# A change to a kernel

A Trainium2 kernel in Tile. Each change is traced through the code before it is run; then its result is given, and at the end why.

## The inputs

From the reference program:

~~~python
D_MODEL = 2048
BATCH = 1
SEQ = 256
DEPTH = 2
CHUNK = 64
PE_DIM = 256
EPS = 1e-6
RNN_WIDTH = 2048
RNN_BLOCKS = 16
RNN_BLOCK = 128
CONV_WIDTH = 4
LRU_C = 8.0
ATT_HEADS = 16
HEAD_DIM = 128
KV_HEADS = 4
ATT_WIDTH = 2048
KV_WIDTH = 512
IDX_HEADS = 16
IDX_DIM = 64
TOPK_MAX = 256
Q_BLOCK = 128
N_BUCKETS = 32
MAX_DISTANCE = 128
SG_CHUNK = 128
SG_GROUPS = 16
SG_GROUP = 128
SG_WIDTH = 2048
EVEN_SPLITS = (RNN_WIDTH, RNN_WIDTH, ATT_WIDTH, KV_WIDTH, KV_WIDTH, ATT_WIDTH, IDX_HEADS * IDX_DIM, IDX_DIM, IDX_HEADS)
EVEN_IN = 2 * RNN_WIDTH + 2 * ATT_WIDTH + 2 * KV_WIDTH + IDX_HEADS * IDX_DIM + IDX_DIM + IDX_HEADS
ODD_IN = 3 * SG_WIDTH
N_EVEN = (DEPTH + 1) // 2
N_ODD = DEPTH // 2
kernel_name = 'hybrid_rglru_dsa_sgu_trunk'
_first_inputs = setup_inputs
~~~

The reference program's inputs, by name, type and shape:

~~~text
x: float32 [1, 256, 2048]
p: float32 [2, 1, 256, 256]
norm_gain: float32 [2, 2048]
rel_bias: float32 [32, 16]
even_w_in: float32 [1, 2048, 10320]
conv_w: float32 [1, 4, 2048]
conv_b: float32 [1, 2048]
lru_w_r: float32 [1, 16, 128, 128]
lru_b_r: float32 [1, 16, 128]
lru_w_i: float32 [1, 16, 128, 128]
lru_b_i: float32 [1, 16, 128]
lru_lambda: float32 [1, 2048]
q_norm: float32 [1, 128]
k_norm: float32 [1, 128]
even_w_out: float32 [1, 4096, 2048]
odd_w_in: float32 [1, 2048, 6144]
sg_ln_g: float32 [1, 2048]
sg_ln_b: float32 [1, 2048]
sg_w_s: float32 [1, 16, 128, 128]
sg_b_s: float32 [1, 16, 128]
odd_w_out: float32 [1, 2048, 2048]
pe_w: float32 [2, 256, 2048]
pe_gate_norm: float32 [2, 2048]
pe_w_gate: float32 [2, 2048, 2048]
~~~

## The kernel

This version passes the check below. Parts that the changes do not touch are left out, as marked.

~~~python
from collections import deque
from contextlib import ExitStack
import concourse.bass as bass
import concourse.tile as tile
from concourse import mybir
from concourse._compat import with_exitstack
import concourse._compat as _compat
def _quiet(msg, *args, **kwargs):
    pass
_compat.warn_once_per_call_stack = _quiet
_compat.log.warn_once_per_call_stack = _quiet
bass.log.warn_once_per_call_stack = _quiet
F32 = mybir.dt.float32
F32R = mybir.dt.float32r
AF = mybir.ActivationFunctionType
OP = mybir.AluOpType
AX = mybir.AxisListType
PSUM = bass.MemoryType.PSUM
DRAM = bass.MemoryType.DRAM
T = 256
D = 2048
KT = 16
PAIRS = 8
H = 16
KV = 4
IH = 16
EPS = 1e-6
IDX_SCALE = (64 ** -0.5) * (16 ** -0.5)
NEG = -1e30
OUT_OF_RANGE = -3.0e38
TAKEN = -3.4e38
TAKEN_ABOVE = -3.39e38
GELU_C = 0.7978845608028654
GELU_A = 0.044715
C_NG = 0
C_PG = 32
C_CW = 64
C_CB = 128
C_BR = 144
C_BI = 160
C_LAM = 176
C_QN = 192
C_KN = 193
C_ALL = 194
N_BUCKET_COLS = 384
PAIRED = ('o',)
LOADS_AHEAD = 5
AHEAD = 3
class Kept(list):
    pass
class Chunk:
    def __init__(self, ap, cols, mm, half=False):
        self.ap, self.cols, self.mm, self.half = ap, cols, mm, half
        self.prev = self.next = self.raw = self.hl = None
        self.spawn = []
    def follows(self, prev):
        self.prev = prev
        if prev is not None:
            prev.next = self
class Trunk:
    def __init__(self, ctx, tc, a):
        self.tc, self.nc, self.a = tc, tc.nc, a
        pool = lambda name, bufs, **k: ctx.enter_context(tc.tile_pool(name=name, bufs=bufs, **k))
        self.const = pool("const", 1)
        self.small = pool("small", 4)
        self.wraw = pool("wraw", 14)
        self.whl = pool("whl", 5)
        self.buf = pool("buf", 52)
        self.ps = pool("ps", 8, space=PSUM)
        self.dram = pool("dram", 1, space=DRAM)
        self.chunks = []
        self.bg = []
        self.n = 0
        self.done = set()
    def name(self, s):
        self.n += 1
        return f"{s}{self.n}"
    def t(self, shape=(128, 512), dt=F32, name="t"):
        return self.buf.tile(list(shape), dt, tag="b", name=self.name(name))
    def sm(self, shape, name="s"):
        return self.small.tile(shape, F32, tag="s" + "x".join(map(str, shape)), name=self.name(name))
    def kept(self, shape, name="c"):
        return self.const.tile(list(shape), F32, name=self.name(name))
    def pa(self, name="pa"):
        return self.ps.tile([128, 512], F32, tag="a", name=self.name(name))
    def pg(self, name="pg"):
        return self.ps.tile([128, 512], F32, tag="a", name=self.name(name))
    def spawn(self, gen, delay=0):
        self.bg.append([delay, gen])
    def advance(self):
        for e in list(self.bg):
            if e[0] > 0:
                e[0] -= 1
                continue
            try:
                step = next(e[1])
                e[0] = (step or 1) - 1
            except StopIteration:
                self.bg.remove(e)
    def until(self, *keys):
        while not all(k in self.done for k in keys):
            yield
    def wl(self):
        i = self.wnext
        self.wnext += 1
        return [self.a["w"][i, :, o:o + 1024] for o in (0, 1024)]
    def issue_load(self, j):
        c = self.chunks[j]
        if c.prev is None:
            c.raw = self.wraw.tile([128, 1024], F32, tag="raw", name=self.name("raw"))
            self.nc.sync.dma_start(c.raw[:, :c.cols], c.ap)
    def issue_split(self, j):
        nc = self.nc
        c = self.chunks[j]
        raw = c.raw[:, :c.cols]
        hi = self.whl.tile([128, 1024], F32R, tag="hi", name=self.name("hi"))
        lo = self.whl.tile([128, 1024], F32R, tag="lo", name=self.name("lo"))
        nc.scalar.activation(hi[:, :c.cols], raw, AF.Copy)
        self.last_lo = nc.vector.tensor_tensor(lo[:, :c.cols], raw, hi[:, :c.cols].bitcast(F32), op=OP.subtract)
        c.hl = (hi, lo)
        if c.next is not None:
            c.next.raw = c.raw
            nc.gpsimd.dma_start(c.raw, c.next.ap, accum_op=OP.add)
    def feed(self, j, ahead=AHEAD):
        while self.next_split < len(self.chunks) and self.next_split <= j + ahead:
            while self.next_load < len(self.chunks) and self.next_load <= self.next_split + LOADS_AHEAD:
                self.issue_load(self.next_load)
                self.next_load += 1
            self.issue_split(self.next_split)
            self.next_split += 1
    def unit(self, aps, acts, post, n=512, nk=KT, bank=None, order=None):
        st = {}
        bank = bank or self.pg
        order = order or list(range(nk // 2))
        def mm(c):
            def f(hi, lo):
                if c == order[0]:
                    st["ps"] = [bank(), bank()]
                xs = acts()
                for t in range(2):
                    ts = slice(t * 128, (t + 1) * 128)
                    ps = st["ps"][t][:, :n]
                    for k in range(2):
# ... lines 144 to 146 left out
                        xh, xl = xh[:, kt % 2, ts], xl[:, kt % 2, ts]
                        self.nc.tensor.matmul(ps, xh, wh, start=(c == order[0] and k == 0), stop=False)
                        self.nc.tensor.matmul(ps, xh, wl, start=False, stop=False)
                        self.last_mm = self.nc.tensor.matmul(ps, xl, wh, start=False, stop=(c == order[-1] and k == 1))
                if c == order[-1]:
                    post(st["ps"])
            return f
        return [Chunk(aps[c], 2 * n, mm(c)) for c in order]
    def wunit(self, acts, post, order=None):
        return self.unit(sum((self.wl() for _ in range(4)), []), acts, post, order=order)
    def put(self, *lists):
        for x in lists:
            self.chunks += x
    def spair(self, p, acts, sums, post, order=(0, 1, 2, 3)):
        nc = self.nc
        blk = lambda b, c: self.a["w7"][p, b, c]
        st = {}
        x = lambda par, t: lambda j, i: acts()[j][i][:, par, t * 128:(t + 1) * 128]
        z = lambda n: lambda j, i: sums()[j][i][:, n]
        def first(b):
            if st.get(b) is None:
                st[b] = self.pg(b)
                return True
            return False
        def mm(b, a, c):
            def f(hi, lo):
                new = first(b)
                for k in range(2):
                    j = 2 * c + k
                    wh, wl = hi[:, k * 512:(k + 1) * 512], lo[:, k * 512:(k + 1) * 512]
                    ah, al = a(j, 0), a(j, 1)
                    nc.tensor.matmul(st[b], ah, wh, start=new and k == 0, stop=False, skip_group_check=True)
                    nc.tensor.matmul(st[b], al, wh, start=False, stop=False, skip_group_check=True)
                    self.last_mm = nc.tensor.matmul(st[b], ah, wl, start=False, stop=(c == order[3] and k == 1),
                                                    skip_group_check=True)
                if c == order[3]:
                    after[b].pop(0)()
            return f
        def z_p1():
            st["p1"] = self.t(name="p1")
            nc.scalar.activation(st["p1"], st["Z"], AF.Copy)
        def z_p2():
            st["c11"] = self.t(name="c11")
            nc.scalar.activation(st["c11"], st["Z"], AF.Copy)
        def v_p5():
            st["c22"] = self.t(name="c22")
            nc.vector.tensor_tensor(st["c22"], st["V"], st["p1"], op=OP.add)
        def u_p6():
            st["c12"] = self.t(name="c12")
            nc.vector.tensor_tensor(st["c12"], st["U"], st["p1"], op=OP.add)
        def v_p3():
            nc.vector.scalar_tensor_tensor(st["c12"], st["V"], -1.0, st["c12"], op0=OP.mult, op1=OP.subtract)
        def u_p7():
            nc.vector.scalar_tensor_tensor(st["c22"], st["U"], -1.0, st["c22"], op0=OP.mult, op1=OP.subtract)
            post[1](Kept([st["c12"], st["c22"]]))
        def u_p4():
            nc.vector.tensor_tensor(st["p1"], st["U"], st["p1"], op=OP.add)
            post[0](Kept([st["c11"], st["p1"]]))
        after = {"Z": [z_p1, z_p2], "V": [v_p5, v_p3], "U": [u_p6, u_p7, u_p4]}
        out, chains = [], {}
        for b, w, chain, a in (("Z", 0, 0, x(0, 0)), ("V", 1, 0, z(1)), ("Z", 2, 1, x(1, 0)), ("U", 3, 0, z(2)),
                               ("V", 3, 2, z(3)), ("U", 1, 2, z(0)), ("U", 2, 0, x(1, 1))):
            for i, c in enumerate(order):
                q = Chunk(blk(w, c), 1024, mm(b, a, c), half=i % 2 == 0)
                q.follows(chains.get((chain, c)))
                chains[chain, c] = q
                out.append(q)
        return out
    def zip(self, cs, pairs, tail=0, extra=((), ())):
        cs, ss = list(cs), []
        for i, p in enumerate(pairs):
            last = i + 1 == len(pairs)
            ss += p[0 if i == 0 else 4:20]
            ss += [None, *extra[0], *p[20:24], *extra[1]] if last and extra[0] else p[20:24]
            ss += ([None] * (2 if extra[1] else 3) if last else pairs[i + 1][:4]) + p[24:]
        n = len(ss) - ss.count(None)
        free = len(cs) - tail - ss.count(None)
        out, due = [], 0
        for q in ss:
            if q is None:
                out.append(cs.pop(0))
                continue
            out.append(q)
            due += free
            if due >= n:
                due -= n
                out.append(cs.pop(0))
        self.chunks += out + cs
    def sums(self, src, g):
        nc = self.nc
# ... lines 237 to 247 left out
    def split(self, src, gain=None, scale=None):
        nc = self.nc
        hi = self.t(src.shape, F32R, "xh")
        lo = self.t(src.shape, F32R, "xl")
        if gain is not None:
            for s in range(2):
                g = gain[:, s:s + 1]
                nc.scalar.activation(hi[:, s], src[:, s], AF.Copy, scale=g)
                nc.vector.scalar_tensor_tensor(lo[:, s], src[:, s], g, hi[:, s].bitcast(F32),
                                               op0=OP.mult, op1=OP.subtract)
        elif scale is not None:
            nc.scalar.activation(hi, src, AF.Copy, scale=scale)
            nc.vector.scalar_tensor_tensor(lo, src, scale, hi.bitcast(F32), op0=OP.mult, op1=OP.subtract)
        else:
            nc.scalar.activation(hi, src, AF.Copy)
            nc.vector.tensor_tensor(lo, src, hi.bitcast(F32), op=OP.subtract)
        return hi, lo
    def fm(self, a0, a1, name="fm"):
        pt = self.pa(name)
        with self.tc.issue_after(self.last_mm.ins):
            for k in range(2):
                for t, x in ((0, a0), (1, a1)):
                    self.nc.tensor.transpose(pt[:, k * T + t * 128:k * T + (t + 1) * 128],
                                             x[:, k * 128:(k + 1) * 128], self.ident)
        return pt.rearrange("p (a b) -> p a b", a=2)
    def rms(self, ss, key):
        nc = self.nc
        m = self.sm([128, 2])
        nc.vector.tensor_reduce(m, ss, axis=AX.X, op=OP.add)
        nc.vector.tensor_scalar(m, m, 1.0 / D, EPS, op0=OP.mult, op1=OP.add)
        r = self.kept([128, 4], "r" + key)
        nc.gpsimd.tensor_tensor(r[:, 0:2], m, self.mhalf[:, 0:2], op=OP.pow)
        nc.gpsimd.tensor_scalar(r[:, 2:4], r[:, 0:2], 0.5, None, op0=OP.mult)
        self.r[key] = r
        self.done.add("r" + key)
    def rt(self, key, t):
        return self.r[key][:, t:t + 1]
    def rth(self, key, t):
        return self.r[key][:, 2 + t:3 + t]
    def consts(self):
        nc, a = self.nc, self.a
        self.cols = self.kept([128, C_ALL], "cols")
        nc.sync.dma_start(self.cols, a["cols"])
        self.ident = self.kept([128, 128], "ident")
        nc.gpsimd.dma_start(self.ident, a["ident"])
        self.mhalf = self.kept([128, 8], "mhalf")
        nc.gpsimd.memset(self.mhalf, -0.5)
        warm = self.kept([128, 8], "warm")
        nc.scalar.activation(warm, self.mhalf, AF.Tanh)
        self.r = {}
    def bias_table(self):
        nc, a = self.nc, self.a
        rel = self.kept([32, H], "rel")
        nc.gpsimd.dma_start(rel, a["rel_bias"])
        oh = self.kept([32, N_BUCKET_COLS], "oh")
        nc.gpsimd.dma_start(oh, a["onehot"])
        yield 4
        ps = self.pa("bt")
        with self.tc.issue_after(self.last_mm.ins):
            nc.tensor.matmul(ps[:H, :N_BUCKET_COLS], rel, oh, start=True, stop=True)
        sb = self.t([H, N_BUCKET_COLS], name="bt")
        nc.scalar.activation(sb, ps[:H, :N_BUCKET_COLS], AF.Copy)
        bd = self.bias_d = self.dram.tile([H, 128, 512], F32, name="bias_d")
        yield
        nc.scalar.dma_start(bass.AP(tensor=bd.tensor, offset=bd.offset, ap=[[128 * 512, H], [513, 128], [1, 383]]),
                            sb[:, None, :383].to_broadcast([H, 128, 383]))
        self.done.add("bias")
    def lru_params(self):
        nc = self.nc
        lam = self.cols[:, C_LAM:C_LAM + 16]
        sm = lambda: self.kept([128, 16], "lp")
        ab, e, w, w2, acc, den = sm(), sm(), sm(), sm(), sm(), sm()
        self.sp2, self.spm4 = sm(), sm()
# ... lines 321 to 341 left out
    def idx_task(self, i, ps):
        nc = self.nc
        cp = lambda o, x: nc.scalar.activation(o, x, AF.Copy)
        if i == 0:
            self.iq = [[self.t(name="iq") for _ in range(2)] for _ in range(2)]
# ... lines 347 to 377 left out
    def iq_task(self, j):
# ... lines 379 to 386 left out
        for step in range(3):
# ... lines 388 to 397 left out
            if step < 2:
                ps = [self.pa("sc") for _ in range(2)]
                for c0, c1, q0 in ((0, 256, 128), (256, 384, 0)):
                    for b in (0, 64):
                        nc.tensor.matmul(ps[b // 64][:, c0:c1], iq[b:b + 64, step, q0:q0 + 128],
                                         self.ik[b:b + 64, 0:c1 - c0], start=True, stop=True)
                for i in range(2):
                    r = self.t([128, 384], name="rl")
                    nc.scalar.activation(r, ps[i][:, :384], AF.Relu)
                    rl.append((2 * step + i, r))
            if step == 1 and j < 3:
                self.spawn(self.iq_task(j + 1))
            yield 2
        if j == 3:
# ... lines 412 to 426 left out
    def evac(self, ps, key, name):
        out = []
        for t in range(2):
            x = ps[t] if isinstance(ps, Kept) else self.t(name=name)
            self.nc.scalar.activation(x, ps[t], AF.Copy, scale=self.rt(key, t))
            out.append(x)
        return out
    def head_sums(self, xs, ss):
        sq = self.t([128, 128], name="sq")
        for t in range(2):
            for h in range(4):
                x = xs[t][:, h * 128:(h + 1) * 128]
                self.nc.vector.scalar_tensor_tensor(sq, x, 1.0, x, op0=OP.mult, op1=OP.mult, accum_out=ss[:, t, h:h + 1])
    def flat(self, x):
        return x.rearrange("p a b -> p (a b)")
    def k_task(self, ps):
# ... lines 443 to 450 left out
        nc.vector.tensor_scalar(rk, ss, 1.0 / 128, EPS, op0=OP.mult, op1=OP.add)
        nc.gpsimd.tensor_tensor(self.flat(rk), self.flat(rk), self.mhalf, op=OP.pow)
        yield
        for t in range(2):
# ... lines 455 to 461 left out
        for p in range(2):
            pt = self.fm(ks[0][:, p * T:(p + 1) * T], ks[1][:, p * T:(p + 1) * T], "kt")
            kt = self.t([128, 2, T], name="kT")
            nc.scalar.activation(kt, pt, AF.Copy, scale=gg[:, 0:1])
            self.kT.append(kt)
        self.done.add("k")
    def v_task(self, ps):
        self.v = self.evac(ps, "x", "v")
        self.done.add("v")
        yield
    def q_task(self, g, ps):
# ... lines 473 to 478 left out
        nc.vector.tensor_scalar(rq, ss, 128 * EPS, None, op0=OP.add)
        nc.gpsimd.tensor_tensor(self.flat(rq), self.flat(rq), self.mhalf, op=OP.pow)
        self.rq[g] = rq
        qT = []
        for p in range(2):
            pt = self.fm(qs[0][:, p * T:(p + 1) * T], qs[1][:, p * T:(p + 1) * T], "qt")
            x = self.t([128, 2, T], name="qT")
            nc.scalar.activation(x, pt, AF.Copy)
            qT.append(x)
        yield
        yield from self.until("mask", "k", "v", "bias")
        for p in range(2):
            self.spawn(self.head_pair(g, p, qT[p]), 0)
            yield 5
    def head_pair(self, g, p, qT):
# ... lines 494 to 496 left out
        bd = self.bias_d
        nc.gpsimd.dma_start(bt, bass.AP(tensor=bd.tensor, offset=bd.offset + h0 * 128 * 512 + 127,
                                        ap=[[512, 128], [128 * 512, 2], [1, T]]))
        lg, bm, L, PT = [], [], [], []
        yield
        kT = self.kT[g // 2][:, g % 2]
        for h in range(2):
            b = self.t([128, 384], name="bm")
            nc.gpsimd.tensor_tensor(b[:, 0:256], bt[:, h], self.mb[:, 0:256], op=OP.add)
            nc.gpsimd.tensor_tensor(b[:, 256:384], bt[:, h, 128:256], self.mb[:, 256:384], op=OP.add)
            bm.append(b)
            ps = self.pa("lg")
            nc.tensor.matmul(ps[:, 0:256], qT[:, h, 128:256], kT, start=True, stop=True)
            nc.tensor.matmul(ps[:, 256:384], qT[:, h, 0:128], kT[:, 0:128], start=True, stop=True)
            lg.append(ps)
        yield
        parts = ((0, 256, 1), (256, 384, 0))
        mx = self.sm([128, 4])
        sm = self.sm([128, 4])
        for h in range(2):
            l = self.t([128, 384], name="L")
            for i, (c0, c1, t) in enumerate(parts):
                x = 2 * i + h
                nc.vector.scalar_tensor_tensor(l[:, c0:c1], lg[h][:, c0:c1], self.rq[g][:, t, 2 * p + h:2 * p + h + 1],
                                               bm[h][:, c0:c1], op0=OP.mult, op1=OP.add)
                nc.vector.tensor_reduce(mx[:, x:x + 1], l[:, c0:c1], axis=AX.X, op=OP.max, negate=True)
            L.append(l)
            yield
        for h in range(2):
            for i, (c0, c1, t) in enumerate(parts):
                x = 2 * i + h
                nc.scalar.activation(L[h][:, c0:c1], L[h][:, c0:c1], AF.Exp, bias=mx[:, x:x + 1],
# ... lines 529 to 534 left out
        for h in range(2):
            pt = self.pa("pt")
            for o, c in ((0, 256), (128, 0), (256, 128)):
                nc.tensor.transpose(pt[:, o:o + 128], L[h][:, c:c + 128], self.ident)
            x = self.t([128, 384], name="PT")
            nc.scalar.activation(x, pt[:, :384], AF.Copy)
            PT.append(x)
        yield
        po = self.pa("o")
        kv = slice(g * 128, (g + 1) * 128)
        for h in range(2):
            o0, o1 = h * 128, T + h * 128
            nc.tensor.matmul(po[:, o0:o0 + 128], PT[h][:, 0:128], self.v[0][:, kv], start=True, stop=True)
            nc.tensor.matmul(po[:, o1:o1 + 128], PT[h][:, 128:256], self.v[0][:, kv], start=True, stop=False)
            nc.tensor.matmul(po[:, o1:o1 + 128], PT[h][:, 256:384], self.v[1][:, kv], start=False, stop=True)
        yield from self.until(f"gb{g}")
        y = self.t(name="yb")
# ... lines 552 to 561 left out
    def gb_task(self, g, ps):
        nc = self.nc
        out = []
        for t in range(2):
            th = self.t(name="gb")
            nc.scalar.activation(th, ps[t], AF.Tanh, scale=self.rth("x", t))
            nc.vector.scalar_tensor_tensor(th, th, 1.0, ps[t], op0=OP.add, op1=OP.mult)
            out.append(th)
        self.sgb[g] = out
        self.done.add(f"gb{g}")
        yield
    def ga_task(self, c, ps):
# ... lines 574 to 576 left out
        for t in range(2):
            th = self.t(name="th")
            nc.scalar.activation(th, ps[t], AF.Tanh, scale=self.rth("x", t))
            nc.vector.scalar_tensor_tensor(th, th, 1.0, xs[t], op0=OP.add, op1=OP.mult)
            out.append(th)
        yield
        for p in range(2):
# ... lines 584 to 587 left out
    def xa_task(self, c, ps):
# ... lines 589 to 599 left out
        for a0, d, ti in st:
            nc.gpsimd.tensor_tensor(d, d, ti, op=OP.mult)
        yield 2
        for p, (a0, d, ti) in enumerate(st):
            j = 2 * c + p
            h = self.t([128, 2, T], name="hs")
            for s in range(2):
                nc.vector.tensor_tensor_scan(h[:, s], a0[:, s], d[:, s], 0.0, op0=OP.mult, op1=OP.add)
# ... lines 608 to 611 left out
    def lru_gates(self, j, xa, st, p):
        nc = self.nc
        col = lambda c: self.cols[:, c:c + 1]
        w = self.t([128, 4, 128], name="lw")
        nc.gpsimd.dma_start(w, self.a["lru_w"][j])
        xc = self.t([128, 2, T], name="xc")
        for s in range(2):
# ... lines 619 to 630 left out
        for gate, b in ((0, self.hbr), (1, self.hbi)):
            pg = self.pa("gate")
            x = self.t([128, 2, T], name="tg")
            for s in range(2):
                g, o = gate * 2 + s, pg[:, s * T:(s + 1) * T]
                nc.tensor.matmul(o, wh[:, g], xh[:, s], start=True, stop=False)
                nc.tensor.matmul(o, wh[:, g], xl[:, s], start=False, stop=False)
                nc.tensor.matmul(o, wl[:, g], xh[:, s], start=False, stop=True)
            for s in range(2):
                f = 2 * j + s
                nc.scalar.activation(x[:, s], pg[:, s * T:(s + 1) * T], AF.Tanh, bias=b[:, f:f + 1], scale=0.5)
            th.append(x)
        yield
        tr, ti = th
# ... lines 645 to 657 left out
    def squares(self, h, key, c, t):
        if key not in self.ss:
            self.ss[key] = self.kept([128, 2, 4], "ss")
            self.nss[key] = 0
        j = self.t(name="junk")
        self.nc.scalar.activation(j, h, AF.Square, accum_out=self.ss[key][:, t, c:c + 1])
    def to_acts(self, hs, c, key, gain_col):
        for p in range(2):
            j = 2 * c + p
            o = p * T
            g = self.cols[:, gain_col + 2 * j:gain_col + 2 * j + 2]
            pt = self.fm(hs[0][:, o:o + T], hs[1][:, o:o + T], "ht")
            self.hs.setdefault(key, {})[j] = self.split(pt, g)
            if key in PAIRED:
                self.spawn(self.sums_task(key, j, self.sums(pt, (g[:, 0:1], g[:, 1:2]))))
        for t in range(2):
            self.squares(hs[t], key, c, t)
        self.nss[key] += 1
        if self.nss[key] == 4:
            self.rms(self.ss[key], key)
    def sums_task(self, key, j, s):
        self.ssum.setdefault(key, {})[j] = self.split(s)
        yield
    def load_x(self, c, name="xr"):
        xs = []
        for t in range(2):
            x = self.t(name=name)
            self.nc.sync.dma_start(x, self.a["x"][t * 128:(t + 1) * 128, c * 512:(c + 1) * 512])
            xs.append(x)
        return xs
    def add_x_task(self, c, ps):
        xs = self.load_x(c)
        yield
        for t in range(2):
            self.nc.vector.tensor_tensor(xs[t], ps[t], xs[t], op=OP.add)
        self.h[c] = xs
    def park(self, c):
        hs = self.h.pop(c)
        for t in range(2):
            self.hd[c, t] = self.dram.tile([128, 512], F32, name=self.name("hd"))
            self.nc.sync.dma_start(self.hd[c, t], hs[t])
    def fetch(self, c):
        self.h[c] = []
        for t in range(2):
            h = self.t(name="hr")
            self.nc.sync.dma_start(h, self.hd[c, t])
            self.h[c].append(h)
    def add_h_task(self, c, layer, ps):
        if layer == 1:
            self.fetch(c)
            yield
        hs = self.h[c]
        for t in range(2):
            self.nc.vector.tensor_tensor(hs[t], ps[t], hs[t], op=OP.add)
        yield
        if layer == 1:
            self.park(c)
        self.to_acts(hs, c, f"g{layer}", C_PG + 16 * layer)
        yield
    def gate_task(self, c, layer, ps):
        nc = self.nc
        yield from self.until(f"rg{layer}")
        key = f"g{layer}"
        e = self.e.pop((layer, c))
        if layer == 1:
            self.fetch(c)
            yield
        hs = self.h[c]
        last = layer == 1 and c == 3
        step = 256 if last else 512
        for t in range(2):
            z = self.t(name="z")
            for o in range(0, 512, step):
                s = slice(o, o + step)
                nc.scalar.activation(z[:, s], ps[t][:, s], AF.Tanh, scale=self.rth(key, t))
                nc.vector.scalar_tensor_tensor(z[:, s], z[:, s], 1.0, e[t][:, s], op0=OP.add, op1=OP.mult)
                nc.vector.scalar_tensor_tensor(hs[t][:, s], z[:, s], 0.5, hs[t][:, s], op0=OP.mult, op1=OP.add)
                if layer == 1:
                    nc.sync.dma_start(self.a["out"][t * 128:(t + 1) * 128, c * 512 + o:c * 512 + o + step], hs[t][:, s])
        if layer == 0:
            self.park(c)
            yield 2
            self.to_acts(hs, c, "o", C_NG + 16)
        yield
    def load_p(self, layer):
        p = self.t([128, 2, T], name="p")
        self.nc.gpsimd.dma_start(p, self.a["pT"][layer])
        yield 2
        self.pT[layer] = {0: self.split(p)}
    def gelu2(self, xs):
        nc = self.nc
        ys = []
        for x in xs:
            y = self.t(name="ge")
            nc.scalar.activation(y, x, AF.Square)
            nc.vector.scalar_tensor_tensor(y, y, 1.0 / GELU_A, x, op0=OP.add, op1=OP.mult)
            ys.append(y)
            yield
        for x, y in zip(xs, ys):
            nc.scalar.activation(y, y, AF.Tanh, scale=GELU_C * GELU_A)
            nc.vector.scalar_tensor_tensor(x, y, 1.0, x, op0=OP.add, op1=OP.mult)
            yield
    def ov_task(self, c, ps):
        nc = self.nc
        yield from self.until("ro")
        if not self.st:
            self.st = [self.kept([128, 4, 6], "bn") for t in range(2)]
        vs = self.evac(ps, "o", "v")
        yield from self.gelu2(vs)
        for t in range(2):
            nc.vector.bn_stats(self.st[t][:, c], vs[t])
            self.ov[c, t] = vs[t]
        yield
        if len(self.ov) == 8:
            yield from self.ln()
        elif len(self.ov) == 4:
            self.load_ln(2)
            self.load_ln(3)
    def load_ln(self, c):
        self.lnp[c] = []
        for src in ("ln_g", "ln_b"):
            x = self.t(name=src)
            ap = self.a[src]
            self.nc.scalar.dma_start(x, bass.AP(tensor=ap.tensor, offset=ap.offset + c * 512, ap=[[0, 128], [1, 512]]))
            self.lnp[c].append(x)
    def ln(self):
        nc = self.nc
        mv, sc = [], []
        for t in range(2):
            m = self.sm([128, 2])
            nc.vector.bn_aggr(m, self.flat(self.st[t]))
            v = self.sm([128, 2])
            nc.vector.tensor_scalar(v[:, 0:1], m[:, 1:2], 0.25, EPS, op0=OP.mult, op1=OP.add)
            nc.gpsimd.tensor_tensor(v[:, 1:2], v[:, 0:1], self.mhalf[:, 0:1], op=OP.pow)
            nc.vector.tensor_scalar(v[:, 1:2], v[:, 1:2], 0.5, None, op0=OP.mult)
            mv.append(m)
            sc.append(v)
        yield
        for i, c in enumerate((2, 3, 0, 1)):
            g, b = self.lnp.pop(c)
            if i < 2:
                self.load_ln(i)
            yield
            for t in range(2):
                v = self.ov[c, t]
                nc.vector.scalar_tensor_tensor(v, v, mv[t][:, 0:1], g, op0=OP.subtract, op1=OP.mult)
                nc.vector.scalar_tensor_tensor(v, v, sc[t][:, 1:2], b, op0=OP.mult, op1=OP.add)
                yield
            self.done.add(f"vn{c}")
    def odd_params(self):
        nc, a = self.nc, self.a
        self.bs = self.kept([128, 16], "bs")
        nc.gpsimd.dma_start(self.bs, a["b_s"])
        self.ws = []
        for i in range(4):
            w = self.t([128, 4, 128], name="ws")
            nc.gpsimd.dma_start(w, a["wsT"][i])
            nc.gpsimd.memset(w[64:128, :, 0:64], 0.0)
            self.ws.append(w)
            yield
    def ou_task(self, c, ps):
        us = self.evac(ps, "o", "u")
        yield from self.gelu2(us)
        self.u[c] = us
        self.done.add(f"u{c}")
    def mix_task(self, c):
        nc = self.nc
        yield from self.until(f"vn{c}", f"u{c}")
        yield
        for t in range(2):
            pm = self.pa("mix")
            for i in range(4):
                s = slice(i * 128, (i + 1) * 128)
                nc.tensor.matmul(pm[:, s], self.ws[c][:, i], self.ov[c, t][:, s], start=True, stop=True)
            u = self.u[c][t]
            for i in range(4):
                s = slice(i * 128, (i + 1) * 128)
                g = 4 * c + i
                nc.vector.scalar_tensor_tensor(u[:, s], pm[:, s], self.bs[:, g:g + 1], u[:, s], op0=OP.add, op1=OP.mult)
            yield
        self.done.add(f"mix{c}")
    def og_task(self, c, ps):
        nc = self.nc
        ys = []
        yield from self.until(f"mix{c}")
        for t in range(2):
            y = self.t(name="og")
            nc.scalar.activation(y, ps[t], AF.Tanh, scale=self.rth("o", t))
            nc.vector.scalar_tensor_tensor(y, y, 1.0, ps[t], op0=OP.add, op1=OP.mult)
            nc.vector.scalar_tensor_tensor(y, y, self.rt("o", t), self.u[c][t], op0=OP.mult, op1=OP.mult)
            ys.append(y)
        yield 2
        for p in range(2):
            o = p * T
            yt = self.fm(ys[0][:, o:o + T], ys[1][:, o:o + T], "yt")
            self.y[2 * c + p] = self.split(yt, scale=0.25)
            if "y" in PAIRED:
                self.spawn(self.sums_task("y", 2 * c + p, self.sums(yt, (0.25, 0.25))))
        yield
    def post(self, task, *args, delay=0):
        return lambda ps: self.spawn(task(*args, ps), delay)
    def come(self, key):
        return ([4, 5, 6, 7, 2, 3, 0, 1], (2, 3, 1, 0)) if key in PAIRED else (list(range(8)), (0, 1, 2, 3))
    def stage(self, key, prev, p, acts, task, *args, before=None, lead=5, tail=0):
        pre = (lambda c: before(c)) if before else (lambda c: [])
        order, by4 = self.come(prev)
        if key not in PAIRED:
            for c in range(4):
                self.put(pre(c), self.wunit(acts, self.post(task, c, *args), order=order))
            return
        plain = sum((pre(c) + self.wunit(acts, self.post(task, c, *args), order=order) for c in (2, 3)), [])
        pair = self.spair(p, acts, lambda: self.ssum[key], [self.post(task, c, *args) for c in (0, 1)], order=by4)
        self.put(plain[:lead])
        self.zip(plain[lead:], [pair], tail, (pre(1), pre(0)))
    def gate_layer(self, layer, p, **kw):
        e = lambda c: self.unit([self.a["pe_w"][layer, c]], lambda: self.pT[layer],
                                lambda ps: self.e.__setitem__((layer, c), ps), nk=2, bank=self.pa)
        self.stage(f"g{layer}", "y" if layer else "", p, lambda: self.hs[f"g{layer}"], self.gate_task, layer, before=e, **kw)
    def program(self):
        nc, a = self.nc, self.a
        self.wnext = 0
        self.next_load = self.next_split = 0
        self.rq, self.sgb, self.yb, self.sga, self.ya, self.ss = {}, {}, {}, {}, {}, {}
        self.h, self.hs, self.pT, self.e, self.ov, self.u, self.y = {}, {}, {}, {}, {}, {}, {}
        self.nss = {}
        self.st, self.lnp = None, {}
        self.xs, self.ssum, self.hd = {}, {}, {}
        xs = lambda: self.xs
        for i in range(3):
            self.put(self.unit([a["idx_w"][i, :, o * 736:(o + 1) * 736] for o in range(8)], xs,
                               self.post(self.idx_task, i), n=368))
        wu = lambda acts, task, *args, **kw: self.put(self.wunit(acts, self.post(task, *args), **kw))
        wu(xs, self.k_task)
        wu(xs, self.v_task)
        for g in range(4):
            wu(xs, self.q_task, g)
            wu(xs, self.gb_task, g)
        for c in range(4):
            wu(xs, self.xa_task, c)
            wu(xs, self.ga_task, c)
        for c in range(4):
            wu(lambda: self.yb, self.add_x_task, c)
        for c in range(4):
            wu(lambda: self.ya, self.add_h_task, c, 0)
        self.chunks[-8].spawn.append(lambda: self.load_p(0))
        index = {k: i for i, k in enumerate(PAIRED)}
        self.gate_layer(0, index.get("g0"))
        by2, by4 = self.come("g0")
        hs, so = lambda: self.hs["o"], lambda: self.ssum["o"]
        plain = [self.wunit(hs, self.post(task, c), order=by2) for task in (self.ov_task, self.ou_task, self.og_task) for c in (2, 3)]
        pairs = [self.spair(len(PAIRED) + i - 1 if i else index["o"], hs, so, [self.post(task, 0), self.post(task, 1)],
                            order=by4)
                 for i, task in enumerate((self.ov_task, self.ou_task, self.og_task))]
        for c in range(4):
            plain[2][0].spawn.append(lambda c=c: self.mix_task(c))
        plain[2][0].spawn.append(self.odd_params)
        plain = sum(plain, [])
        self.put(plain[:4])
        self.zip(plain[4:], pairs)
        n = len(self.chunks)
        self.stage("y", "o", index.get("y"), lambda: self.y, self.add_h_task, 1)
        self.chunks[n + 8].spawn.append(lambda: self.load_p(1))
        self.gate_layer(1, index.get("g1"), tail=3)
        x = []
        def load_xt(j):
            t = self.t([128, 2, T], name="x")
            nc.sync.dma_start(t, a["xT"][:, 2 * j:2 * j + 2])
            x.append(t)
        with self.tc.manual_schedule():
            self.consts()
            self.issue_load(0)
            load_xt(0)
            self.issue_load(1)
            load_xt(1)
            self.issue_load(2)
            for j in range(2, PAIRS):
                load_xt(j)
            self.next_load = 3
            for j in range(PAIRS):
                g = self.cols[:, C_NG + 2 * j:C_NG + 2 * j + 2]
                if j in (0, 1, 3):
                    self.feed(-1, {0: 1, 1: 2, 3: 3}[j])
                self.xs[j] = self.split(x[j], g)
        def x_norm():
            for c in range(4):
                for t, v in enumerate(self.load_x(c, "xn")):
                    if t == 0:
                        self.squares(v, "x", c, t)
                    else:
                        nc.vector.scalar_tensor_tensor(v, v, 1.0, v, op0=OP.mult, op1=OP.mult,
                                                       accum_out=self.ss["x"][:, t, c:c + 1])
                yield
            self.rms(self.ss["x"], "x")
        self.spawn(x_norm(), 8)
        self.spawn(self.bias_table(), 8)
        for j in range(len(self.chunks)):
            if j == 96:
                with self.tc.issue_after(self.last_lo.ins):
                    self.lru_params()
            c = self.chunks[j]
            for mk in c.spawn:
                self.spawn(mk())
            self.feed(j)
            c.mm(*c.hl)
            if not c.half:
                self.advance()
        while self.bg:
            self.advance()
@with_exitstack
def trunk(ctx, tc, a):
    Trunk(ctx, tc, a).program()
def _buckets():
    import numpy as np
    large = ((8, 8), (12, 9), (16, 10), (23, 11), (32, 12), (46, 13), (64, 14), (91, 15))
    oh = np.zeros((32, N_BUCKET_COLS), np.float32)
    for m in range(N_BUCKET_COLS):
        rel = m - 255
        n = abs(rel)
        b = n if n < 8 else [v for lo, v in large if n >= lo][-1]
        oh[b + (16 if rel > 0 else 0), m] = 1.0
    return oh
def _layout(i):
    import numpy as np
    c = lambda v: np.ascontiguousarray(np.asarray(v))
    def tm(w):
        n = w.shape[1] // 512
        return w.reshape(4, 4, 128, n, 512).transpose(3, 0, 2, 1, 4).reshape(n * 4, 128, 2048)
    colsf = lambda v: np.asarray(v).reshape(-1, 128).T
    we = np.asarray(i["even_w_in"])[0]
    wo = np.asarray(i["even_w_out"])[0]
    od = np.asarray(i["odd_w_in"])[0]
    oo = np.asarray(i["odd_w_out"])[0]
    wg = np.asarray(i["pe_w_gate"])
    o = np.cumsum([0, 2048, 2048, 2048, 512, 512, 2048, 1024, 64, 16])
    xa, ga, q, k, v, gb, iq, ik, iw = (we[:, o[n]:o[n + 1]] for n in range(9))
    parts = [tm(k), tm(v)]
    for b in range(4):
        s = slice(512 * b, 512 * (b + 1))
        parts += [tm(q[:, s]), tm(gb[:, s])]
    for b in range(4):
        s = slice(512 * b, 512 * (b + 1))
        parts += [tm(xa[:, s]), tm(ga[:, s])]
    ov, ou, og = od[:, 2048:4096], od[:, :2048], od[:, 4096:]
    seven = lambda w: w[:, :1024].reshape(4, 2, 2, 128, 2, 512).transpose(2, 4, 0, 3, 1, 5).reshape(4, 4, 128, 1024)
    plain = lambda key, w: tm(w[:, 1024:] if key in PAIRED else w)
    parts += [tm(wo[2048:]), tm(wo[:2048]), plain("g0", wg[0]), plain("o", ov), plain("o", ou), plain("o", og),
              plain("y", oo), plain("g1", wg[1])]
    whole = {"g0": wg[0], "o": ov, "y": oo, "g1": wg[1]}
    w7 = np.stack([seven(whole[k]) for k in PAIRED] + [seven(ou), seven(og)])
    idx = np.concatenate([ik, iw, iq], axis=1).reshape(KT, 128, 3, 368).transpose(2, 1, 0, 3).reshape(3, 128, KT * 368)
    pe = np.asarray(i["pe_w"]).reshape(2, 2, 128, 4, 512).transpose(0, 3, 2, 1, 4).reshape(2, 4, 128, 1024)
    cols = np.concatenate([colsf(i["norm_gain"]), colsf(i["pe_gate_norm"]), colsf(np.asarray(i["conv_w"])[0]),
                           colsf(i["conv_b"]), colsf(i["lru_b_r"]), colsf(i["lru_b_i"]), colsf(i["lru_lambda"]),
                           colsf(i["q_norm"]), colsf(i["k_norm"])], axis=1)
    lw = np.stack([np.asarray(i["lru_w_r"])[0], np.asarray(i["lru_w_i"])[0]]).reshape(2, PAIRS, 2, 128, 128)
    lw = lw.transpose(1, 3, 0, 2, 4).reshape(PAIRS, 128, 4, 128)
    wsT = np.asarray(i["sg_w_s"])[0].reshape(4, 4, 128, 128).transpose(0, 3, 1, 2)
    return {
        "w": np.concatenate(parts, axis=0),
        "w7": c(w7),
        "idx_w": c(idx),
        "pe_w": c(pe),
        "cols": c(cols),
        "lru_w": c(lw),
        "wsT": c(wsT),
        "b_s": c(np.asarray(i["sg_b_s"])[0].T),
        "ln_g": c(np.asarray(i["sg_ln_g"])[0]),
        "ln_b": c(np.asarray(i["sg_ln_b"])[0]),
        "rel_bias": c(i["rel_bias"]),
        "x": c(np.asarray(i["x"])[0]),
        "xT": c(np.asarray(i["x"])[0].reshape(T, KT, 128).transpose(2, 1, 0)),
        "pT": c(np.asarray(i["p"])[:, 0].reshape(2, T, 2, 128).transpose(0, 3, 2, 1)),
        "ident": np.eye(128, dtype=np.float32),
        "onehot": _buckets(),
    }
def kernel(**inputs):
    import numpy as np
    import concourse.bacc as bacc
    from concourse.bass_utils import run_bass_kernel_spmd
    nc = bacc.Bacc("TRN2", target_bir_lowering=False, num_devices=1)
    arrays = _layout(inputs)
    a = {k: nc.dram_tensor("in_" + k, list(v.shape), F32, kind="ExternalInput").ap() for k, v in arrays.items()}
    a["out"] = nc.dram_tensor("out", [T, D], F32, kind="ExternalOutput").ap()
    with tile.TileContext(nc) as tc:
        trunk(tc, a)
    r = run_bass_kernel_spmd(nc, [{"in_" + k: v for k, v in arrays.items()}], core_ids=[0])
    return np.asarray(r.results[0]["out"]).reshape(1, T, D)
~~~

## The check

Each version is built for the chip and then run in the instruction-level simulator with its race detector on. The run must end, and the outputs must be finite and agree with the reference within bounds. A version can fail by a data race, a semaphore race, a deadlock, NaN or inf, wrong values, a read of memory that it has not written, or a refusal by the build. The simulator fills memory that was never written with NaN and refuses most reads of bytes that still belong to an earlier tile. Tile gives a tile its slot at its first write; tiles of one tag take their slots in the order in which the code first writes them, while other ready work may be reordered; a deadlock over slots is found when the kernel is built.

## Change 1, to the kernel above

~~~diff
--- before.py
+++ after.py
@@ -44,6 +44,7 @@
 C_ALL = 194
 N_BUCKET_COLS = 384
 PAIRED = ('o',)
+O_PAIRS = 3
 LOADS_AHEAD = 5
 AHEAD = 3
 class Kept(list):
@@ -710,7 +711,7 @@
         for t in range(2):
             self.nc.vector.tensor_tensor(hs[t], ps[t], hs[t], op=OP.add)
         yield
-        if layer == 1:
+        if layer == 1 and "g1" in PAIRED:
             self.park(c)
         self.to_acts(hs, c, f"g{layer}", C_PG + 16 * layer)
         yield
@@ -719,7 +720,7 @@
         yield from self.until(f"rg{layer}")
         key = f"g{layer}"
         e = self.e.pop((layer, c))
-        if layer == 1:
+        if layer == 1 and "g1" in PAIRED:
             self.fetch(c)
             yield
         hs = self.h[c]
@@ -770,15 +771,12 @@
         yield
         if len(self.ov) == 8:
             yield from self.ln()
-        elif len(self.ov) == 4:
-            self.load_ln(2)
-            self.load_ln(3)
     def load_ln(self, c):
         self.lnp[c] = []
         for src in ("ln_g", "ln_b"):
             x = self.t(name=src)
             ap = self.a[src]
-            self.nc.scalar.dma_start(x, bass.AP(tensor=ap.tensor, offset=ap.offset + c * 512, ap=[[0, 128], [1, 512]]))
+            self.nc.gpsimd.dma_start(x, bass.AP(tensor=ap.tensor, offset=ap.offset + c * 512, ap=[[0, 128], [1, 512]]))
             self.lnp[c].append(x)
     def ln(self):
         nc = self.nc
@@ -806,6 +804,9 @@
             self.done.add(f"vn{c}")
     def odd_params(self):
         nc, a = self.nc, self.a
+        for c in (2, 3):
+            self.load_ln(c)
+            yield 3
         self.bs = self.kept([128, 16], "bs")
         nc.gpsimd.dma_start(self.bs, a["b_s"])
         self.ws = []
@@ -901,21 +902,23 @@
             wu(lambda: self.ya, self.add_h_task, c, 0)
         self.chunks[-8].spawn.append(lambda: self.load_p(0))
         index = {k: i for i, k in enumerate(PAIRED)}
+        mark = len(self.chunks)
         self.gate_layer(0, index.get("g0"))
         by2, by4 = self.come("g0")
+        self.chunks[mark + 18].spawn.append(self.odd_params)
         hs, so = lambda: self.hs["o"], lambda: self.ssum["o"]
-        plain = [self.wunit(hs, self.post(task, c), order=by2) for task in (self.ov_task, self.ou_task, self.og_task) for c in (2, 3)]
+        tasks = (self.ov_task, self.ou_task, self.og_task)
+        plain = [self.wunit(hs, self.post(task, c), order=by2)
+                 for i, task in enumerate(tasks) for c in range(2 if i < O_PAIRS else 0, 4)]
         pairs = [self.spair(len(PAIRED) + i - 1 if i else index["o"], hs, so, [self.post(task, 0), self.post(task, 1)],
-                            order=by4)
-                 for i, task in enumerate((self.ov_task, self.ou_task, self.og_task))]
+                            order=by4) for i, task in enumerate(tasks[:O_PAIRS])]
         for c in range(4):
             plain[2][0].spawn.append(lambda c=c: self.mix_task(c))
-        plain[2][0].spawn.append(self.odd_params)
         plain = sum(plain, [])
         self.put(plain[:4])
-        self.zip(plain[4:], pairs)
+        self.zip(plain[4:], pairs, tail=3 if O_PAIRS == 3 else 10)
         n = len(self.chunks)
-        self.stage("y", "o", index.get("y"), lambda: self.y, self.add_h_task, 1)
+        self.stage("y", "o" if O_PAIRS == 3 else "", index.get("y"), lambda: self.y, self.add_h_task, 1)
         self.chunks[n + 8].spawn.append(lambda: self.load_p(1))
         self.gate_layer(1, index.get("g1"), tail=3)
         x = []
@@ -1000,10 +1003,10 @@
     ov, ou, og = od[:, 2048:4096], od[:, :2048], od[:, 4096:]
     seven = lambda w: w[:, :1024].reshape(4, 2, 2, 128, 2, 512).transpose(2, 4, 0, 3, 1, 5).reshape(4, 4, 128, 1024)
     plain = lambda key, w: tm(w[:, 1024:] if key in PAIRED else w)
-    parts += [tm(wo[2048:]), tm(wo[:2048]), plain("g0", wg[0]), plain("o", ov), plain("o", ou), plain("o", og),
+    parts += [tm(wo[2048:]), tm(wo[:2048]), plain("g0", wg[0]), plain("o", ov), plain("o", ou), tm(og[:, 1024:] if O_PAIRS == 3 else og),
               plain("y", oo), plain("g1", wg[1])]
     whole = {"g0": wg[0], "o": ov, "y": oo, "g1": wg[1]}
-    w7 = np.stack([seven(whole[k]) for k in PAIRED] + [seven(ou), seven(og)])
+    w7 = np.stack([seven(whole[k]) for k in PAIRED] + [seven(w) for w in (ou, og)[:O_PAIRS - 1]])
     idx = np.concatenate([ik, iw, iq], axis=1).reshape(KT, 128, 3, 368).transpose(2, 1, 0, 3).reshape(3, 128, KT * 368)
     pe = np.asarray(i["pe_w"]).reshape(2, 2, 128, 4, 512).transpose(0, 3, 2, 1, 4).reshape(2, 4, 128, 1024)
     cols = np.concatenate([colsf(i["norm_gain"]), colsf(i["pe_gate_norm"]), colsf(np.asarray(i["conv_w"])[0]),
~~~

### Trace

1. The diff, hunk by hunk.
- `O_PAIRS = 3`: new constant.
- `add_h_task`, `gate_task`: `park`/`fetch` for layer 1 now also need `"g1" in PAIRED`, which is false. `self.h[c]` (8 tiles of tag "b") stays in SBUF; a yield goes.
- `ov_task`: the loads of ln columns 2 and 3 go; `load_ln` now issues from gpsimd.
- `odd_params`: loads ln 2 and 3 first, each followed by `yield 3`.
- `program`: `odd_params` is spawned at `mark + 18`; plain and pair lists are parametrised; `zip` gets `tail=3`; the `stage("y", ...)` previous key is conditional.
- `_layout`: `og` and `w7` follow O_PAIRS.

2. Weight order. With O_PAIRS=3, `range(2 if i < O_PAIRS else 0, 4)` gives c = 2, 3 for all three tasks, as before. `tm(og[:, 1024:])` equals the old `plain("o", og)`, since 'o' is paired. `(ou, og)[:2]` yields the same `w7` of three entries, and pair indices 0, 1, 2 are unchanged. Shapes and `wl()` indices agree.

3. Who writes `self.h[c]` before the layer-1 gate? Layer 0 still runs `park`, which pops h and writes `hd`. `add_h_task` at layer 1 keeps its own `if layer == 1: self.fetch(c)`, which the diff does not touch, then adds in place. `gate_task` reads `hs = self.h[c]`. The last add is posted at n+31, fetches and then adds, so it is traced by n+32; the first gate is posted at n+40. Each key exists. The in-place write of `hs` follows the reads by `fm` and `squares` on tracked tiles, so it is ordered.

4. Do eight more resident tiles overflow tag "b" (52) in the y and g1 stages? y holds 8 x 2 = 16, g1 activations up to 16, h 8, pT 2. The sum is 42 even if all overlap. A few temporaries (z, junk, p) stay under 52.

5. When is `odd_params` traced? The g0 stage has 4 x (1+8) = 36 chunks, so `mark + 18` exists and is the e chunk of c=2. Advances: 18 loads ln 2 (2 tiles), 21 loads ln 3 (2), 24 to 27 write the four ws tiles. `self.lnp` is set to `{}` earlier. `bs` is a const tile allocated once, as before. Each `ws` is written by its DMA before the memset, both on tracked tiles.

6. Do these 8 early tiles overfill g0? At advance mark+28 `to_acts` for c=2 runs. Live in code order: g0 activations 16, h[3] 2, h[2] 2, hs["o"] growing to 12, ssum 8, ln 4, ws 4, sum tiles 2, junk 1: 51. pT died at the e chunk mark+27. At mark+29 the two sum splits peak at 16+2+12+8+8+2+2 = 50, then 51 when the second is split. The body of `sums` is partly left out, so an inner temporary may add to this. Would that be a cycle? The 16 g0 tiles are released by matmuls of chunks up to mark+35, whose two banks were first written at chunk mark+28, before this advance. Those matmuls need no new "b" tile, so they can go ahead and free slots.

7. The o stage with tail=3. Plain chunks are 48, 4 put first, 44 in `zip`; None count 3; n = 84; free = 44-3-3 = 38. Popping: 84 x 38/84 = 38, plus 3 for the Nones, leaving 3 at the end. None are lost. ov c2 ends at stream item 9, ov c3 at 27, ou c2 at 45 (formerly 41), ou c3 at 62, og c2 at 80, og c3 after item 84. Pair posts come at 24/32, 52/60 and 80/84.

8. Slots near item 32. hs 16 + ssum 16, ov 8 (four of them pair 0's tiles), ln 4, ws 4, pair 1's p1: 49. The gelu temporaries add up to 2: 51. This is no higher than with loads at ov==4, since those came before item 32 as well.

9. Slots near item 45, the densest place. The delay of ou c2 puts it after pair 1's c12 at item 44. Base 32, ov 8, ws 4, pair 1's p1, c22, c11, c12: 48; u for c=2 adds 2: 50. One gelu tile makes 51. Do ln tiles make it exceed 52? The `ln` generator reaches `load_ln(1)` about nine advances after item 32, near item 41. From there its remaining operations update ov in place and write no new "b" tile, so they can run and release g and b independently of the u write. No cycle forms. Mix c=2 then frees 3 slots.

10. Later: at item 62, 32 + u 8 + ov 4 + ws 2 + p1 1 = 47, plus a gelu tile. At item 80 it is 44, and the og tasks of c=2 and c=1 trade kept and u tiles for y tiles, reaching about 46. Item 84 reaches about 48. All below 52.

11. The later og c3 against the y stage. Reading order is [4,5,6,7,2,3,0,1], so y[6] is needed at chunk n+2. og c3 is posted in chunk n-1, a plain chunk with `half` False, so the advance after it runs `until("mix3")`, long since met (u3 at item 62), writes ys and does `yield 2`. The advance at n is skipped; n+1 writes y[6] and y[7]. Chunk n+2 finds them, with no slack but in time. y[0], y[1] from og c0 (item 84) are written after the first tail chunk.

12. Does the first read of ov/u/ws by `mix_task` still come after writing? It waits on `vn{c}` and `u{c}`. `vn` follows `ln`, which starts near item 37, far after the `ws` list is complete at mark+27. `lnp.pop(2)` finds its entry from mark+18.

13. The moved DMA. `load_ln` on gpsimd is a plain fp32 copy with a zero-step source and a 128-partition SBUF destination. The Trainium skill's DMA page allows a repeating source and assigns gpsimd DMAs to software descriptor generation. It competes with the accumulate DMAs, but it touches different bytes and its completion is waited on by tracked readers.

14. PSUM. In `gate_task` the removed fetch and yield make the read of `ps` sooner. The tail of three chunks keeps og c3's two banks a little longer, while the Z, V and U banks of the last pair end; eight banks suffice for 2 + 3 plus transposes.

15. Weighing. No certain fault was met. The riskiest new access is chunk n+2's read of y[6], closed by `yield 2` in `og_task` resuming at n+1; next is slot pressure near item 45, at 51 of 52. Residual doubt is a slot cycle (D) through the unseen `sums` body or PSUM order. The forecast is a pass.

Verdict before the run: it passes the check (chance of passing: 82 in 100).

### Result

The version passed the check. It also gave the right result on a Trainium2 chip.

## Why change 1 passed

A near version deadlocked:

~~~text
DeadlockException: Deadlock detected!
Tile ge1661_7811 (needed by I-7812, InstActivation from kernel.py::753) is waiting for a slot of tag 'b' of pool 'buf' (bufs=52); all of that tag's slots are held by c111591_7463, c121612_7560, c221571_7385, ln_b1400_6641, ln_b1429_6751, ln_b1440_6809, ln_b1457_6881, ln_g1399_6639, ln_g1428_6749, ln_g1439_6807, ln_g1456_6879, p11553_7300, v1579_7417, v1580_7419, v1659_7807, v1660_7809, ws1486_6991, ws1490_7012, ws1494_7033, ws1498_7054, xh1353_6435, xh1358_6454, xh1368_6491, xh1370_6495, xh1407_6668, xh1412_6687, xh1421_6723, xh1423_6727, xh1464_6908, xh1469_6927, xh1478_6963, xh1480_6967, xh1 [cut]
[cut]
~~~

From that version to this one:

~~~diff
--- before.py
+++ after.py
@@ -794,4 +794,6 @@
         for i, c in enumerate((2, 3, 0, 1)):
             g, b = self.lnp.pop(c)
+            if i < 2:
+                self.load_ln(i)
             yield
             for t in range(2):
@@ -803,5 +805,5 @@
     def odd_params(self):
         nc, a = self.nc, self.a
-        for c in (2, 3, 0, 1):
+        for c in (2, 3):
             self.load_ln(c)
             yield 3
~~~

Slots of tag 'b' (52) were the tightest place. While `ov_task` for c=3 runs its gelu, the code keeps these tiles: 32 hi/lo tiles of `hs["o"]` and `ssum["o"]`, eight `ov` tiles (four of them pair 0's p1, c11, c12 and c22), four `ws`, and the ln tiles. `for c in (2, 3):` in `odd_params` keeps the ln tiles at four, so the sum is 48 and the gelu tile `ge` is the 49th.

The near version loads `(2, 3, 0, 1)` there, which makes eight ln tiles. The message prints exactly four ln_g, four ln_b, four ws, four v and pair 0's four tiles, 20 in all. With the 32 operand tiles (that list is cut, so likely) this fills 52, and `ge1661` finds no slot. The ln tiles are freed only by `ln()`, which runs when `len(self.ov) == 8`. That needs the gelu to finish, so the wait closes on itself.

In the passing version `self.load_ln(i)` fetches c=0 and c=1 inside `ln()`. By then every `ov` is complete, and the operations that free the older ln tiles write in place. The rule, slots taken at the first write in code order and a cycle found at build, is stated with the check. The counts come from the code and the message.

The trace in hindsight. The forecast was right. Steps 8 and 9 decided it: the sum near item 32 stays under 52, and the operations left in `ln()` need no new tile.

Step 15 is false: "slot pressure near item 45, at 51 of 52". That 51 leaves out the ln tiles, and the c=0 and c=1 parameters, four tiles, bring the code-order sum to about 55. Already at `load_ln(1)`, near item 41, the sum is 32 + 8 + 4 + 3 + 6 = 53. What protects this place is the in-place release described in step 9, not spare slots.

Step 6 rested partly on the left-out body of `sums`. The pass settles that doubt, and the PSUM doubt of step 15, for this version.

To carry over. When a change loads parameters earlier into a shared slot tag, count the tiles held at each write before their first consumer can run. Past that point, check that the operations which free them need no new slot.
